# A change to a kernel

A Trainium2 kernel in raw Bass. Each change is traced through the code before it is run; then its result is given, and at the end why.

## The inputs

From the reference program:

~~~python
D_MODEL = 1024
BATCH = 1
SEQ = 1024
DEPTH = 1
DEC_BATCH = 1
DEC_SEQ = 64
PAST_LEN = 512
CHUNK = 64
Q_BLOCK = 128
D_LRU = 1024
N_LRU_HEADS = 8
LRU_HEAD = D_LRU // N_LRU_HEADS
CONV_W = 4
LRU_C = 8.0
N_HEADS = 8
N_KV_HEADS = 2
HEAD_DIM = 128
GROUP = N_HEADS // N_KV_HEADS
D_ATT = N_HEADS * HEAD_DIM
KV_DIM = N_KV_HEADS * HEAD_DIM
N_IDX_HEADS = 8
IDX_DIM = 64
TOPK_MAX = 256
D_MIX = D_LRU + D_ATT
IN_SPLITS = (D_LRU, D_LRU, D_ATT, KV_DIM, KV_DIM, D_ATT, N_IDX_HEADS * IDX_DIM, IDX_DIM, N_IDX_HEADS)
IN_OFFSETS = (1024, 2048, 3072, 3328, 3584, 4608, 5120, 5184)
D_IN = 5192
EPS = 1e-6
kernel_name = "hybrid_rglru_dsa_stream_step"
_drawn_inputs = setup_inputs
def setup_inputs(seed: int = 0) -> dict:
    key = jax.random.key(seed)
    ks = jax.random.split(key, 24)
    f32 = jnp.float32
    nrm = lambda k, s, sc: jax.random.normal(k, s, f32) * sc
    u = jax.random.uniform(ks[20], (DEPTH, D_LRU), f32, 0.9, 0.999)
    p = u ** (1.0 / LRU_C)
    lru_lambda = jnp.log(p) - jnp.log1p(-p)
    return {
        "x_prompt": nrm(ks[0], (BATCH, SEQ, D_MODEL), 1.0),
        "x_sample": nrm(ks[1], (DEC_BATCH, DEC_SEQ, D_MODEL), 1.0),
        "c_prompt": nrm(ks[2], (BATCH, D_MODEL), 1.0),
        "c_sample": nrm(ks[3], (DEC_BATCH, D_MODEL), 1.0),
        "cache_k": nrm(ks[4], (DEPTH, DEC_BATCH, PAST_LEN, N_KV_HEADS, HEAD_DIM), 1.0),
        "cache_v": nrm(ks[5], (DEPTH, DEC_BATCH, PAST_LEN, N_KV_HEADS, HEAD_DIM), 1.0),
        "cache_idx_k": nrm(ks[6], (DEPTH, DEC_BATCH, PAST_LEN, IDX_DIM), 1.0),
        "state_lru_h": nrm(ks[7], (DEPTH, DEC_BATCH, D_LRU), 0.5),
        "state_conv": nrm(ks[8], (DEPTH, DEC_BATCH, CONV_W - 1, D_LRU), 1.0),
        "w_mod": nrm(ks[9], (DEPTH, D_MODEL, 3 * D_MODEL), 0.5 * D_MODEL ** -0.5),
        "b_mod": nrm(ks[10], (DEPTH, 3 * D_MODEL), 0.02),
        "g_norm": 1.0 + nrm(ks[11], (DEPTH, D_MODEL), 0.02),
        "w_in": nrm(ks[12], (DEPTH, D_MODEL, D_IN), D_MODEL ** -0.5),
        "conv_w": nrm(ks[13], (DEPTH, CONV_W, D_LRU), CONV_W ** -0.5),
        "conv_b": nrm(ks[14], (DEPTH, D_LRU), 0.02),
        "w_r": nrm(ks[15], (DEPTH, N_LRU_HEADS, LRU_HEAD, LRU_HEAD), LRU_HEAD ** -0.5),
        "b_r": nrm(ks[16], (DEPTH, N_LRU_HEADS, LRU_HEAD), 0.02),
        "w_i": nrm(ks[17], (DEPTH, N_LRU_HEADS, LRU_HEAD, LRU_HEAD), LRU_HEAD ** -0.5),
        "b_i": nrm(ks[18], (DEPTH, N_LRU_HEADS, LRU_HEAD), 0.02),
        "lru_lambda": lru_lambda,
        "g_a": 1.0 + nrm(ks[19], (DEPTH, D_LRU), 0.02),
        "g_b": 1.0 + nrm(ks[21], (DEPTH, D_ATT), 0.02),
        "w_out": nrm(ks[22], (DEPTH, D_MIX, D_MODEL), D_MIX ** -0.5),
        "g_final": 1.0 + nrm(ks[23], (D_MODEL,), 0.02),
    }
def setup_inputs(seed=0):
    import zlib
    import numpy as np
    out = dict(_drawn_inputs(seed))
    spreads = {}
    factors = {'g_norm': 2.771, 'b_r': 8.0, 'b_i': 7.042, 'g_a': 8.0, 'g_b': 8.0, 'g_final': 2.902}
    for name, (base, spread) in spreads.items():
        noise = np.random.default_rng([zlib.crc32(name.encode()), seed]).standard_normal(out[name].shape)
        drawn = base * np.exp(spread * noise) if base else spread * noise
        out[name] = __import__('jax').numpy.asarray(drawn.astype(out[name].dtype))
    for name, factor in factors.items():
        out[name] = (out[name] * factor).astype(out[name].dtype)
    return out
~~~

## The kernel

This version passes the check below. Parts that the changes do not touch are left out, as marked.

~~~python
import concourse.bass as bass
import concourse.mybir as mybir
import numpy as np
from concourse.alu_op_type import AluOpType as ALU
F32 = mybir.dt.float32
F32R = mybir.dt.float32r
BF16 = mybir.dt.bfloat16
ACT = mybir.ActivationFunctionType
AX = mybir.AxisListType
P = 128
D = 1024
KT = D // P
T_PROMPT = 1024
T_SAMPLE = 64
S0 = T_PROMPT + 4
TP = S0 + T_SAMPLE
# ... lines 17 to 21 left out
NH, NKV, GROUP = 8, 2, 4
# ... lines 23 to 30 left out
NT = 9
# ... lines 32 to 38 left out
def tile_at(i):
    return (i * P, P) if i < NT - 1 else (S0, T_SAMPLE)
def keys_of(i):
    return (0, P * (i + 1)) if i < NT - 1 else (T_PROMPT, PAST + T_SAMPLE)
def pieces_of(i):
    n = keys_of(i)[1]
# ... lines 45 to 51 left out
def bias_at(i):
    return sum(P * (t + 1) for t in range(min(i, NT - 1)))
SCORES = score_at(NT - 1) + PAST + T_SAMPLE
# ... lines 55 to 77 stand in the diff
SHARED_ROUNDS = TOPK_S // 8
Q_ROUNDS = 13
TOPK_ROUNDS = TOPK_P // 8
def build(nc, a):
    def sem(name):
        return nc.alloc_semaphore(name)
    base = (nc.sbuf_base + 31) // 32 * 32
    def at(name, shape, dt, off):
        return nc.alloc_sbuf_tensor_at(name, shape, dt, offset=off)
# ... lines 87 to 91 left out
    class Zone:
        def __init__(self, start):
            self.start = self.end = start
        def take(self, name, shape, dt):
            t = at(name, shape, dt, self.end)
            self.end += nbytes(shape, dt)
            assert self.end <= nc.sbuf_usable_end, (name, self.end)
            return t
    keep = Zone(base)
    ident = keep.take("ident", [P, P], F32)
    ones = keep.take("ones", [P, P], F32)
# ... lines 103 to 110 left out
    ssq = keep.take("ssq", [P, 3, NT], F32)
# ... lines 112 to 121 left out
    hsq = keep.take("hsq", [P, TP], F32)
    zone_scores = keep.end
# ... lines 124 to 159 left out
    mult = z.take("mult", [P, TP], F32)
# ... lines 161 to 167 left out
    zx = Zone(zone_x)
    k_hi = zx.take("k_hi", [P, NKV, NKEY], F32R)
    k_lo = zx.take("k_lo", [P, NKV, NKEY], F32R)
    v_hi = zx.take("v_hi", [P, 13, NKV * P], F32R)
    v_lo = zx.take("v_lo", [P, 13, NKV * P], F32R)
    bias = zx.take("bias", [P, BIASES], BF16)
    zone_kv = zx.end
    z = Zone(zone_kv)
    k_raw = z.take("k_raw", [P, NKV, NKEY], F32)
    v_raw = at("v_raw", [P, 13, NKV * P], F32, zone_kv)
    z = Zone(max(z.end, zone_kv + nbytes([P, 13, 256], F32)))
    cache_k_rows = z.take("cache_k_rows", [P, 4, NKV * P], F32)
    z = Zone(zone_kv)
    pt_hi = z.take("pt_hi", [P, 2, 512], F32R)
# ... lines 182 to 192 stand in the diff
    woa_lo = z.take("woa_lo", [P, KT, D], F32R)
    q_raw = z.take("q_raw", [P, NH, P], F32)
    small = z.take("small", [P, 4, 8], F32)
    wo_raw = at("wo_raw", [P, 2, D], F32, zone_w)
    z = Zone(zone_x)
    wob_hi = z.take("wob_hi", [P, KT, D], F32R)
    wob_lo = z.take("wob_lo", [P, KT, D], F32R)
    x_res = z.take("x_res", [P, 2, D], F32)
    y_fin = z.take("y_fin", [P, 2, D], F32)
    z = Zone(zone_s)
    y_raw = z.take("y_raw", [P, 2, KT, P], F32)
    z = Zone(zone_wsplit)
    y_hi = z.take("y_hi", [P, 2, KT, P], F32R)
    y_lo = z.take("y_lo", [P, 2, KT, P], F32R)
    z = Zone(zone_scores)
    gate_rows = z.take("gate_rows", [P, 2, D], F32)
    gf_rows = z.take("gf_rows", [P, D], F32)
    acc = z.take("acc", [P, D], F32)
    ps = nc.alloc_psum_tensor("ps", [P, 8, 512], F32)
    q_s = nc.dram_tensor("q_scratch", [NH, P, TP], F32, kind="Internal").ap()
    k_s = nc.dram_tensor("k_scratch", [NKV, P, TP], F32, kind="Internal").ap()
    zb_s = nc.dram_tensor("zb_scratch", [NH, P, TP], F32, kind="Internal").ap()
    y_s = nc.dram_tensor("y_scratch", [2, KT, P, TP], F32, kind="Internal").ap()
# ... lines 216 to 218 left out
    def f32(ap):
        return ap.bitcast(F32)
# ... lines 221 to 290 left out
    ssa_ready = sem("ssa_ready")
# ... lines 292 to 298 left out
    k_hi_done = sem("k_hi_done")
    k_lo_done = sem("k_lo_done")
    v_in = sem("v_in")
# ... lines 302 to 317 stand in the diff
    mixed = sem("mixed")
    o_ready = sem("o_ready")
# ... lines 320 to 325 stand in the diff
    wo_hi_done = sem("wo_hi_done")
    wo_lo_done = sem("wo_lo_done")
# ... lines 328 to 342 left out
    def split3(k, w_part_hi, w_part_lo, x_hi, x_lo, out, first, last):
        nc.tensor.matmul(out, w_part_hi, x_hi, start=first, stop=False)
        nc.tensor.matmul(out, w_part_hi, x_lo, start=False, stop=False)
        return nc.tensor.matmul(out, w_part_lo, x_hi, start=False, stop=last)
    block = nc.Block()
    with block:
        @block.sync
        def _(sp):
# ... lines 351 to 389 left out
            sp.dma_start(a["ik_sample"].rearrange("l b t d -> (l b t) d"),
                         ikw_rows[0:T_SAMPLE, 8, 0:IDX]).then_inc(ik_out, 16)
            load_w(J_Q, QQ)
            load_w(J_Q + 1, QQ + P)
            def store_q(j, head, slot):
                sp.wait_ge(set_read, 3 * j + 3)
                sp.dma_start(q_s[bass.ds(head, 1)].rearrange("h p t -> (h p) t"), stage[:, slot, :]).then_inc(staged[slot], 16)
# ... lines 397 to 405 left out
            for m in range(4):
# ... lines 407 to 413 left out
                if m >= 1:
                    sp.wait_ge(kv_read, 3 * m)
                    sp.dma_start(kv_dst[m - 1][0], kv_rows[:, (m - 1) % 2, 0:8, :]).then_inc(kv_out[(m - 1) % 2], 16)
                    sp.dma_start(kv_dst[m - 1][1], kv_rows[0:T_SAMPLE, (m - 1) % 2, 8, :]).then_inc(kv_out[(m - 1) % 2], 16)
# ... lines 418 to 425 left out
            sp.dma_start(kv_dst[3][1], kv_rows[0:T_SAMPLE, 1, 8, :]).then_inc(kv_out[1], 16)
# ... lines 427 to 439 left out
            def store_zb(j, m, slot):
                sp.wait_ge(zb_scaled, m + 1)
                sp.dma_start(zb_s[bass.ds(m, 1)].rearrange("h p t -> (h p) t"), stage[:, slot, :]).then_inc(staged[slot], 16)
# ... lines 443 to 453 left out
            def load_values():
# ... lines 455 to 459 left out
                sp.dma_start(v_raw[0:T_SAMPLE, 12, :], a["v_sample"].rearrange(
# ... lines 461 to 468 left out
            for m in range(KT):
# ... lines 470 to 474 left out
                sp.dma_start(w_raw[:, slot, :, :], w_mod[:, :, 2 * D + P * m:2 * D + P * (m + 1)]).then_inc(w_landed[slot], 16)
# ... lines 476 to 481 left out
            def load_wo(k):
                if k < 2:
                    sp.wait_ge(gate_ready, KT)
                elif k < KT + 2:
                    sp.wait_ge(wo_lo_done, k - 1)
# ... lines 487 to 524 stand in the diff
            def load_y(e):
                t, half = e // 2, e % 2
                t0, rows_ = tile_at(t)
                if e >= 2:
                    sp.wait_ge(y_lo_done, e - 1)
                sp.dma_start(y_raw[:, e % 2, :, 0:rows_], y_s[half, :, :, t0:t0 + rows_].rearrange("k p t -> p k t")).then_inc(y_in[e % 2], 16)
            def load_x(t):
                rows_ = tile_at(t)[1]
# ... lines 533 to 535 left out
            def store_y(t):
                rows_ = tile_at(t)[1]
                sp.wait_ge(fin_done, t + 1)
# ... lines 539 to 545 stand in the diff
            load_x(0)
            load_x(1)
# ... lines 548 to 561 left out
        def _(pool):
            pool.memset(ident[:, :], 0.0).then_inc(const_zero, 1)
            pool.wait_ge(const_zero, 1)
            pool.affine_select(out=ident[:, :], in_=ident[:, :], compare_op=ALU.not_equal, fill=1.0, base=0,
                               pattern=[[-1, P]], channel_multiplier=1).then_inc(const_done, 1)
            pool.memset(ones[:, :], 1.0).then_inc(const_done, 1)
            pool.memset(x_t[:, :, T_PROMPT:S0], 0.0).then_inc(const_done, 1)
            pool.memset(hsq[:, :], 0.0).then_inc(hsq_step, 1)
# ... lines 570 to 581 left out
            def lru_step(i):
# ... lines 583 to 593 left out
                pool.tensor_tensor(hsq[:, :], hsq[:, :], mult[:, :], ALU.add).then_inc(hsq_step, 1)
            with pool.Fori(0, 8) as i:
                lru_step(i)
            def scale_zb(j, s, m, slot):
                pool.wait_ge(set_read, s * 3 + 3)
                pool.tensor_tensor(stage[:, slot, :], stage[:, slot, :],
                                   vec[:, bass.ds(m + V_GB, 1)].broadcast_to([P, TP]), ALU.mult).then_inc(zb_scaled, 1)
# ... lines 601 to 607 left out
            pool.tensor_tensor(k_lo[:, :, :], k_raw[:, :, :], f32(k_hi[:, :, :]), ALU.subtract).then_inc(k_lo_done, 1)
            pool.wait_ge(v_hi_done, 2)
# ... lines 610 to 639 stand in the diff
                pool.tensor_tensor(y_lo[:, e % 2, :, 0:rows_], y_raw[:, e % 2, :, 0:rows_],
                                   f32(y_hi[:, e % 2, :, 0:rows_]), ALU.subtract).then_inc(y_lo_done, 1)
        @block.scalar
        def _(act):
# ... lines 644 to 646 left out
            for i in range(NT):
                n = tile_at(i)[1]
# ... lines 649 to 651 left out
                nc.scalar.activation(stage[0:n, i % 2, 0:D], x_in[0:n, i, :], ACT.Square,
                                     accum_out=ssq[0:n, 0, i:i + 1]).then_inc(sq_done, 1)
# ... lines 654 to 661 left out
            for i in range(NT):
                t0, n = tile_at(i)
                act.wait_ge(xt_ready, i + 1)
                b = 2 * (i % 3)
                nc.scalar.activation(x_t[:, :, t0:t0 + n],
                                     ps[:, b:b + 2, :].rearrange("p b (k t) -> p (b k) t", t=P)[:, :, 0:n],
                                     ACT.Copy).then_inc(xt_read, 1)
            def split_w(slot, loads, s_before=None, width=P):
# ... lines 670 to 672 left out
                nc.scalar.activation(w_hi[:, slot, :, 0:width], w_raw[:, slot, :, 0:width], ACT.Copy).then_inc(w_hi_done, 1)
            split_w(0, 1, None, 72)
            split_w(1, 1)
            for k in range(KT):
                act.wait_ge(h_full, 2 * k + 2)
                nc.scalar.activation(h_hi[:, k, :], x_t[:, k, :], ACT.Copy).then_inc(h_hi_done, 1)
# ... lines 679 to 693 left out
            nc.scalar.activation(ikw_rows[:, 0:5, :], ps[:, 7, 0:360].rearrange("p (t w) -> p t w", w=72),
                                 ACT.Copy).then_inc(ik_read, 1)
            act.wait_ge(ik_t, 2)
            nc.scalar.activation(ikw_rows[:, 5:8, :], ps[:, 7, 0:216].rearrange("p (t w) -> p t w", w=72), ACT.Copy)
            nc.scalar.activation(ikw_rows[0:T_SAMPLE, 8, :], ps[0:T_SAMPLE, 7, 216:288], ACT.Copy).then_inc(ik_read, 1)
# ... lines 699 to 720 left out
            def read_rows(m):
# ... lines 722 to 728 left out
                nc.scalar.activation(kv_rows[:, slot, 0:4, :], ps[:, 6, :].rearrange("p (t w) -> p t w", w=P),
                                     ACT.Copy).then_inc(kv_read, 1)
                act.wait_ge(kv_t, 3 * m + 2)
                nc.scalar.activation(kv_rows[:, slot, 4:8, :], ps[:, 7, :].rearrange("p (t w) -> p t w", w=P),
                                     ACT.Copy).then_inc(kv_read, 1)
                act.wait_ge(kv_t, 3 * m + 3)
                nc.scalar.activation(kv_rows[0:T_SAMPLE, slot, 8, :], ps[0:T_SAMPLE, 6, 0:P], ACT.Copy).then_inc(kv_read, 1)
# ... lines 736 to 747 left out
            def lru_step(i):
# ... lines 749 to 752 left out
                nc.scalar.activation(cols[:, :].unsqueeze(2), vec[:, :].rearrange(
                    "p (v b) -> p v b", b=KT)[:, :, bass.ds(i, 1)], ACT.Copy).then_inc(cols_done, 1)
# ... lines 755 to 759 left out
                nc.scalar.activation(padded[:, S0:S0 + 3], cols[:, V_SC // 8:V_SC // 8 + 3],
                                     ACT.Copy).then_inc(pad_edge, 1)
# ... lines 762 to 766 left out
                nc.scalar.activation(gw_hi[:, :, :], gw_raw[:, :, :], ACT.Copy).then_inc(gw_hi_done, 1)
                act.wait_ge(taps, i * 3 + 4)
                nc.scalar.activation(conv_hi[:, :], conv[:, :], ACT.Copy).then_inc(conv_hi_done, 1)
# ... lines 770 to 779 left out
                nc.scalar.activation(mult[:, :], decay_t[:, :], ACT.Square).then_inc(decays, 1)
# ... lines 781 to 797 left out
            nc.scalar.activation(lasts_t[:, :], ps[0:64, 7, 0:P], ACT.Copy).then_inc(lasts_read, 1)
            act.wait_ge(k_in, 64)
            for g in range(NKV):
                act.wait_ge(ck_t, g + 1)
                nc.scalar.activation(k_raw[:, g, T_PROMPT:T_PROMPT + PAST], ps[:, 6 + g, :], ACT.Copy).then_inc(ck_read, 1)
            act.wait_ge(ck_read, 2)
            nc.scalar.activation(k_hi[:, :, :], k_raw[:, :, :], ACT.Copy).then_inc(k_hi_done, 1)
# ... lines 805 to 816 stand in the diff
            for kind, n in attention_order():
                if kind == "head":
                    i, g = PASSES[n // GROUP]
                    rows_, keys = tile_at(i)[1], keys_of(i)[1]
                    w = probs_of(n)[0:rows_, 0:keys]
# ... lines 822 to 834 stand in the diff
                    rows_, kr = tile_at(i)[1], key_tiles(i)[t][1]
                    act.wait_ge(turned, n + 1)
                    if n >= 2:
                        act.wait_ge(mixed, n - 1)
                    nc.scalar.activation(pt_hi[0:kr, n % 2, 0:GROUP * rows_], ps[0:kr, 4 + n % 2, 0:GROUP * rows_],
                                         ACT.Copy).then_inc(pt_hi_done, 1)
                elif kind == "out":
# ... lines 842 to 852 stand in the diff
            for b in range(2):
                act.wait_ge(grow_ready, b + 1)
                nc.scalar.activation(gate_rows[:, b, :].rearrange("p (c n) -> p c n", c=2), ps[:, 4 + 2 * b:6 + 2 * b, :],
                                     ACT.Copy).then_inc(grow_read, 1)
            def split_y(e):
                rows_ = tile_at(e // 2)[1]
# ... lines 859 to 861 left out
                nc.scalar.activation(y_hi[:, e % 2, :, 0:rows_], y_raw[:, e % 2, :, 0:rows_], ACT.Copy).then_inc(y_hi_done, 1)
            split_y(0)
            split_y(1)
            for t in range(NT):
                rows_ = tile_at(t)[1]
# ... lines 867 to 870 left out
                nc.scalar.activation(acc[0:rows_, :], y_fin[0:rows_, t % 2, :], ACT.Square,
                                     accum_out=ssq[0:rows_, 0, t:t + 1]).then_inc(fin_sq, 1)
# ... lines 873 to 875 left out
        def _(pe):
# ... lines 877 to 879 left out
            nc.tensor.transpose(ps[:, 7, 120:144], vrows[0:24, 1, :], ident[0:24, 0:24]).then_inc(vec_t, 1)
# ... lines 881 to 934 left out
            for i in range(NT):
                t0, n = tile_at(i)
# ... lines 937 to 948 left out
            for u, (i, h, p_) in enumerate(INDEX_UNITS):
                t0, rows_ = tile_at(i)
# ... lines 951 to 961 left out
            def turn_rows(m):
                slot = (J_K + m) % 2
                pe.wait_ge(set_read, 3 * (J_K + m) + 3)
                for part, tiles in enumerate((range(0, 4), range(4, 8), (8,))):
# ... lines 966 to 973 left out
                    for q, i in enumerate(tiles):
                        t0, n = tile_at(i)
# ... lines 976 to 1003 left out
            for i in range(NT):
                t0, n = tile_at(i)
                x = nc.tensor.matmul(ps[0:n, 6, 2 * i:2 * i + 2], hsq[:, t0:t0 + n], ones[:, 0:2], start=True, stop=True)
            x.then_inc(ssa_ready, 1)
            pe.wait_ge(lru, 56)
            nc.tensor.transpose(ps[0:64, 7, 0:P], lasts[:, :, :].rearrange("p v b -> p (v b)"), ident[:, :]).then_inc(lasts_ready, 1)
            pe.wait_ge(ck_in, 16)
            for g in range(NKV):
                pe.wait_ge(ssa_read if g == 0 else lasts_read, 1)
                for t in range(4):
                    x = nc.tensor.transpose(ps[:, 6 + g, P * t:P * (t + 1)], cache_k_rows[:, t, P * g:P * (g + 1)], ident[:, :])
                x.then_inc(ck_t, 1)
            pe.wait_ge(ck_read, 2)
            for m in range(KT):
# ... lines 1018 to 1020 left out
                    x = nc.tensor.matmul(ps[:, 7, 2 * m:2 * m + 2], w_raw[:, slot, k, :], silc[:, k, :],
                                         start=(k == 0), stop=(k == KT - 1))
# ... lines 1023 to 1038 stand in the diff
                if kind == "head":
                    p_ = n // GROUP
                    i, g = PASSES[p_]
# ... lines 1042 to 1049 stand in the diff
                        off, w = 512 * q, min(512, keys - 512 * q)
                        cols = slice(k0 + off, k0 + off + w)
                        x = split3(0, q_hi[:, h, 0:rows_], q_lo[:, h, 0:rows_], k_hi[:, g, cols], k_lo[:, g, cols],
                                   ps[0:rows_, 2 * (n % 2) + q, 0:w], True, True)
                    x.then_inc(qk_ready, 1)
                elif kind == "turn":
# ... lines 1056 to 1067 stand in the diff
                    i, g = PASSES[p_]
                    rows_ = tile_at(i)[1]
# ... lines 1070 to 1089 stand in the diff
                                         src[:, P * k:P * (k + 1)], start=True, stop=True)
                x.then_inc(grow_ready, 1)
            for e in range(2 * NT):
                t, half = e // 2, e % 2
                rows_ = tile_at(t)[1]
# ... lines 1095 to 1100 stand in the diff
                if e in (2, 3):
                    pe.wait_ge(grow_read, e - 1)
                if e >= 4:
                    pe.wait_ge(out_step, 4 * (t - 1))
                for k in range(KT):
                    for q in range(2):
                        cols = slice(512 * q, 512 * (q + 1))
# ... lines 1108 to 1111 left out
        def _(dve):
            V = nc.vector
            V.memset(ssq[:, :, :], 1.0).then_inc(init_done, 1)
# ... lines 1115 to 1117 left out
            def inv_rms(n, src, dst, rows_=P, cols=slice(0, NT)):
                v, q, t = norm_v[0:rows_, cols], norm_q[0:rows_, cols], norm_t[0:rows_, cols]
                src, dst = src[0:rows_, cols], dst[0:rows_, cols]
                V.tensor_scalar(v, src, 1.0 / D, EPS, ALU.mult, ALU.add).then_inc(rs_step, 1)
                dve.wait_ge(rs_sqrt, n + 1)
                V.reciprocal(dst, q).then_inc(rs_step, 1)
# ... lines 1124 to 1128 left out
                V.tensor_scalar(t, t, -0.5, 1.5, ALU.mult, ALU.add).then_inc(rs_step, 1)
# ... lines 1130 to 1138 left out
            steps = [0]
            def soft_next(ins):
                steps[0] += 1
                ins.then_inc(soft_step, 1)
                dve.wait_ge(soft_step, steps[0])
# ... lines 1144 to 1157 left out
            V.tensor_tensor(mod[:, :, :], ps[:, 6, 0:32].rearrange("p (m b) -> p m b", b=2),
                            vec[:, 0:16].unsqueeze(2).broadcast_to([P, 16, 2]), ALU.add).then_inc(mod_step, 1)
            dve.wait_ge(mod_step, 1)
            V.scalar_tensor_tensor(shiftscale[:, :, :], mod[:, 8:16, :], 1.0,
                                   vec[:, V_GN:V_GN + 8].unsqueeze(2).broadcast_to([P, 8, 2]),
                                   ALU.add, ALU.mult).then_inc(mod_step, 1)
# ... lines 1164 to 1169 left out
            for k in range(KT):
                for b, cols in ((0, slice(0, S0)), (1, slice(S0, TP))):
                    V.tensor_scalar(x_t[:, k, cols], x_t[:, k, cols], shiftscale[:, k, b:b + 1], mod[:, k, b:b + 1],
                                    ALU.mult, ALU.add).then_inc(h_full, 1)
# ... lines 1174 to 1190 left out
            V.tensor_scalar(iw[0:T_SAMPLE, 8, :], ikw_rows[0:T_SAMPLE, 8, IDX:72], IW_SCALE, None, ALU.mult).then_inc(iw_done, 1)
# ... lines 1192 to 1238 left out
            def lru_step(i):
# ... lines 1240 to 1244 left out
                for j in range(1, 4):
                    V.scalar_tensor_tensor(conv[:, :], padded[:, j:j + TP], col(V_CW + 8 * j), conv[:, :],
                                           ALU.mult, ALU.add).then_inc(taps, 1)
# ... lines 1248 to 1250 left out
                V.scalar_tensor_tensor(mult[:, :], mult[:, :], 1.0, tanh_t[:, :], ALU.add, ALU.mult).then_inc(mult_sq, 1)
# ... lines 1252 to 1261 left out
                V.tensor_tensor_scan(hidden[:, :], decay_t[:, :], mult[:, :], 0.0, ALU.mult, ALU.add).then_inc(lru, 1)
# ... lines 1263 to 1274 left out
            dve.wait_ge(ssa_ready, 1)
            V.tensor_copy(ssq[:, 1, 0:8], ps[:, 6, 0:16:2]).then_inc(out_small, 1)
            V.tensor_copy(ssq[0:T_SAMPLE, 1, 8:9], ps[0:T_SAMPLE, 6, 16:17]).then_inc(ssa_read, 1)
            dve.wait_ge(out_small, 1)
            dve.wait_ge(ssa_read, 1)
            inv_rms(1, ssq[:, 1, :], rstd[:, 1, :])
# ... lines 1281 to 1292 left out
            V.tensor_scalar(bias[0:T_SAMPLE, bias_at(8):], scores[0:T_SAMPLE, score_at(8):], TAKEN, BIAS,
                            ALU.not_equal, ALU.mult).then_inc(bias_done, 1)
            dve.wait_ge(bias_done, 5)
            dve.wait_ge(gate_ready, KT)
            V.tensor_tensor(gate_cols[:, :, :], ps[:, 7, 0:16].rearrange("p (m b) -> p m b", b=2),
# ... lines 1298 to 1312 stand in the diff
                    p_ = n // GROUP
                    i, g = PASSES[p_]
                    rows_, keys = tile_at(i)[1], keys_of(i)[1]
                    dve.wait_ge(qk_ready, n + 1)
                    if n >= 8:
                        dve.wait_ge(turned, TURNS_UPTO[p_ - 2])
# ... lines 1319 to 1321 left out
                    V.tensor_tensor_reduce(probs_of(n)[0:rows_, 0:keys], src, bias[0:rows_, bias_at(i):bias_at(i) + keys],
                                           1.0, NEG, ALU.add, ALU.max, small[0:rows_, 0, c:c + 1]).then_inc(logits, 1)
                    dve.wait_ge(logits, n + 1)
                    V.tensor_scalar(small[0:rows_, 1, c:c + 1], small[0:rows_, 0, c:c + 1], -SM_SCALE, None,
                                    ALU.mult).then_inc(max_neg, 1)
                    for u in waiting:
                        invert(u)
# ... lines 1329 to 1339 stand in the diff
                elif kind == "out":
# ... lines 1341 to 1356 stand in the diff
            for b in range(2):
                dst = acc if b == 0 else y_fin[:, 0, :]
                for k in range(KT):
                    V.tensor_scalar(dst[:, P * k:P * (k + 1)], ident[:, :], gate_cols[:, k, b:b + 1], None,
                                    ALU.mult).then_inc(diag_done, 1)
            for k in range(KT):
                dve.wait_ge(wo_hi_done, KT + k + 1)
                V.tensor_tensor(wob_lo[:, k, :], wo_raw[:, k % 2, :], f32(wob_hi[:, k, :]), ALU.subtract).then_inc(wob_lo_done, 1)
            dve.wait_ge(gf_in, 16)
            dve.wait_ge(grow_read, 2)
            for t in range(NT):
                rows_ = tile_at(t)[1]
                r = slice(0, rows_)
# ... lines 1370 to 1378 left out
                V.scalar_tensor_tensor(acc[r, :], banks(2 * t + 1), rstd[r, 2, t:t + 1], acc[r, :],
                                       ALU.mult, ALU.add).then_inc(out_step, 1)
# ... lines 1381 to 1386 left out
                V.tensor_tensor(y, acc[r, :], x_res[r, t % 2, :], ALU.add).then_inc(out_step, 1)
# ... lines 1388 to 1390 left out
TURNS_UPTO = [sum(len(key_tiles(i)) for i, _ in PASSES[:p + 1]) for p in range(len(PASSES))]
# ... lines 1392 to 1413 left out
~~~

## The check

Each version is built for the chip and then run in the instruction-level simulator with its race detector on. The run must end, and the outputs must be finite and agree with the reference within bounds. A version can fail by a data race, a semaphore race, a deadlock, NaN or inf, wrong values, a read of memory that it has not written, or a refusal by the build. The simulator fills memory that was never written with NaN and refuses most reads of bytes that still belong to an earlier tile.

## Change 1, to the kernel above

~~~diff
--- before.py
+++ after.py
@@ -55,23 +55,29 @@
 BIASES = bias_at(NT - 1) + PAST + T_SAMPLE
 INDEX_TILES = (7, 6, 5, 4, 3, 2, 8)
 INDEX_UNITS = [(i, h, p) for i in INDEX_TILES for h in range(NH) for p in range(len(pieces_of(i)))]
-PASSES = [(i, g) for i in (7, 6, 5, 4, 3, 2, 1, 0, 8) for g in range(NKV)]
+PASSES = [(i, g) for i in (0, 1, 8, 2, 3, 4, 5, 6, 7) for g in range(NKV)]
 def key_tiles(i):
     k0, n = keys_of(i)
     return [(k0 + P * t, min(P, n - P * t)) for t in range((n + P - 1) // P)]
 def attention_order():
-    steps = [("head", u) for u in range(GROUP)]
+    steps = [("head", u) for u in range(GROUP)] + [("turn", 0)]
     x = 0
     for a, (i, g) in enumerate(PASSES):
         kts = len(key_tiles(i))
-        heads = list(range(GROUP * (a + 1), GROUP * (a + 2))) if a + 1 < len(PASSES) else []
+        more = a + 1 < len(PASSES)
+        heads = [("head", u) for u in range(GROUP * (a + 1), GROUP * (a + 2))] if more else []
+        at_once = -(-GROUP // max(1, kts - 3))
         for t in range(kts):
-            steps.append(("turn", x + t))
-            due = len(heads) if t == kts - 1 else max(0, GROUP * (t + 1) // kts - (GROUP - len(heads)))
-            for _ in range(min(due, len(heads))):
-                steps.append(("head", heads.pop(0)))
-            steps.append(("mix", x + t))
-        x += kts
+            last = t == kts - 1
+            if last:
+                steps += heads
+                heads = []
+            if more or not last:
+                steps.append(("turn", x + 1))
+            steps.append(("mix", x))
+            x += 1
+            steps += heads[:at_once]
+            heads = heads[at_once:]
         steps.append(("out", a))
     return steps
 TURNS = [(a, t) for a, (i, g) in enumerate(PASSES) for t in range(len(key_tiles(i)))]
@@ -182,11 +188,14 @@
     pt_lo = z.take("pt_lo", [P, 2, 512], F32R)
     q_hi = z.take("q_hi", [P, NH, P], F32R)
     q_lo = z.take("q_lo", [P, NH, P], F32R)
+    diag_b = z.take("diag_b", [P, 4, P], F32)
     z = Zone(zone_s)
     silu_zb = z.take("silu_zb", [P, NH, P], F32)
     y_b = z.take("y_b", [P, 512], F32)
     o_sq = z.take("o_sq", [P, 512], F32)
-    probs_a = at("probs_a", [P, 4, D], F32, zone_scores)
+    z = Zone(zone_scores)
+    probs_a = z.take("probs_a", [P, 4, D], F32)
+    diag_a = z.take("diag_a", [P, 4, P], F32)
     probs_b = at("probs_b", [P, 4, D], F32, zone_wsplit)
     z = Zone(zone_h)
     woa_hi = z.take("woa_hi", [P, KT, D], F32R)
@@ -302,16 +311,16 @@
     v_hi_done = sem("v_hi_done")
     v_lo_done = sem("v_lo_done")
     bias_done = sem("bias_done")
-    q_in = sem("q_in")
+    q_in = [sem(f"q_in{i}") for i in range(2)]
     q_hi_done = sem("q_hi_done")
     q_lo_done = sem("q_lo_done")
-    zb_in = sem("zb_in")
+    zb_in = [sem(f"zb_in{i}") for i in range(2)]
     qk_ready = sem("qk_ready")
     logits = sem("logits")
     max_neg = sem("max_neg")
     exp_done = sem("exp_done")
     inv_done = sem("inv_done")
-    probs_done = sem("probs_done")
+    diag_ready = sem("diag_ready")
     turned = sem("turned")
     pt_hi_done = sem("pt_hi_done")
     pt_lo_done = sem("pt_lo_done")
@@ -320,6 +329,7 @@
     o_sq_done = sem("o_sq_done")
     yb_done = sem("yb_done")
     yb_out = sem("yb_out")
+    osum = sem("osum")
     ssb_ready = sem("ssb_ready")
     ssb_read = sem("ssb_read")
     wo_in = [sem(f"wo_in{i}") for i in range(2)]
@@ -487,38 +497,43 @@
                 else:
                     sp.wait_ge(wob_lo_done, k - KT - 1)
                 sp.dma_start(wo_raw[:, k % 2, :], w_out[k]).then_inc(wo_in[k % 2], 16)
-            def load_q(n):
-                i = PASSES[2 * n][0]
+            def load_q(p_):
+                i, g = PASSES[p_]
                 t0, rows_ = tile_at(i)
-                if n == 0:
+                if p_ == 0:
                     sp.wait_ge(v_lo_done, 2)
                     for s in range(2):
                         sp.wait_ge(staged[s], 16 * 9)
-                else:
-                    sp.wait_ge(q_lo_done, n)
-                sp.dma_start(q_raw[:, :, 0:rows_], q_s[:, :, t0:t0 + rows_].rearrange("h p t -> p h t")).then_inc(q_in, 16)
-            def load_zb(n):
-                i = PASSES[2 * n][0]
+                if p_ >= 2:
+                    sp.wait_ge(q_lo_done, p_ - 1)
+                heads = slice(GROUP * g, GROUP * (g + 1))
+                sp.dma_start(q_raw[:, heads, 0:rows_],
+                             q_s[heads, :, t0:t0 + rows_].rearrange("h p t -> p h t")).then_inc(q_in[g], 16)
+            def load_zb(p_):
+                i, g = PASSES[p_]
                 t0, rows_ = tile_at(i)
-                if n >= 1:
-                    sp.wait_ge(yb_done, 2 * n)
-                sp.dma_start(silu_zb[:, :, 0:rows_], zb_s[:, :, t0:t0 + rows_].rearrange("h p t -> p h t")).then_inc(zb_in, 16)
+                if p_ >= 2:
+                    sp.wait_ge(yb_done, p_ - 1)
+                heads = slice(GROUP * g, GROUP * (g + 1))
+                sp.dma_start(silu_zb[:, heads, 0:rows_],
+                             zb_s[heads, :, t0:t0 + rows_].rearrange("h p t -> p h t")).then_inc(zb_in[g], 16)
+            load_q(0)
+            load_q(1)
+            load_zb(0)
+            load_zb(1)
             load_wo(0)
             load_wo(1)
-            load_q(0)
-            load_zb(0)
             for p_, (i, g) in enumerate(PASSES):
-                n = p_ // 2
                 t0, rows_ = tile_at(i)
-                if g == 0 and n + 1 < NT:
-                    load_q(n + 1)
-                if 2 <= p_ + 2 < KT:
+                if p_ + 2 < len(PASSES):
+                    load_q(p_ + 2)
+                if p_ + 2 < KT:
                     load_wo(p_ + 2)
                 sp.wait_ge(yb_done, p_ + 1)
                 sp.dma_start(y_s[1, GROUP * g:GROUP * (g + 1), :, t0:t0 + rows_].rearrange("h p t -> p h t"),
                              y_b[:, 0:GROUP * rows_].rearrange("p (h t) -> p h t", h=GROUP)).then_inc(yb_out, 16)
-                if g == 1 and n + 1 < NT:
-                    load_zb(n + 1)
+                if p_ + 2 < len(PASSES):
+                    load_zb(p_ + 2)
             for k in range(KT, 2 * KT):
                 load_wo(k)
             sp.dma_start(gf_rows[:, :], a["g_final"].rearrange("(b d) -> b d", b=1).broadcast_to([P, D])).then_inc(gf_in, 16)
@@ -539,7 +554,7 @@
                 sp.dma_start(row_slice(y_rows, t), y_fin[0:rows_, t % 2, :]).then_inc(y_out[t % 2], 16)
             sp.wait_ge(ya_out, 128)
             sp.wait_ge(yb_out, 16 * len(PASSES))
-            sp.wait_ge(ssb_ready, len(PASSES))
+            sp.wait_ge(osum, 3 * len(PASSES) + 1)
             sp.wait_ge(mixed, len(TURNS))
             for e in range(2):
                 load_y(e)
@@ -610,30 +625,33 @@
             pool.tensor_tensor(v_lo[:, 0:12, :], v_raw[:, 0:12, :], f32(v_hi[:, 0:12, :]), ALU.subtract).then_inc(v_lo_done, 1)
             pool.tensor_tensor(v_lo[0:T_SAMPLE, 12, :], v_raw[0:T_SAMPLE, 12, :],
                                f32(v_hi[0:T_SAMPLE, 12, :]), ALU.subtract).then_inc(v_lo_done, 1)
-            def probs_of(u):
-                return probs_a[:, u % 8, :] if u % 8 < 4 else probs_b[:, u % 8 - 4, :]
-            def split_q(n):
-                rows_ = tile_at(PASSES[2 * n][0])[1]
-                pool.wait_ge(q_hi_done, n + 1)
-                pool.tensor_tensor(q_lo[:, :, 0:rows_], q_raw[:, :, 0:rows_], f32(q_hi[:, :, 0:rows_]),
+            def split_q(p_):
+                i, g = PASSES[p_]
+                rows_ = tile_at(i)[1]
+                heads = slice(GROUP * g, GROUP * (g + 1))
+                pool.wait_ge(q_hi_done, p_ + 1)
+                pool.tensor_tensor(q_lo[:, heads, 0:rows_], q_raw[:, heads, 0:rows_], f32(q_hi[:, heads, 0:rows_]),
                                    ALU.subtract).then_inc(q_lo_done, 1)
             split_q(0)
-            for u in range(GROUP * len(PASSES)):
-                p_ = u // GROUP
-                i, g = PASSES[p_]
-                n = keys_of(i)[1]
-                rows_ = tile_at(i)[1]
-                pool.wait_ge(inv_done, u + 1)
-                w = probs_of(u)[0:rows_, 0:n]
-                pool.tensor_tensor(w, w, small[0:rows_, 3, u % 8:u % 8 + 1].broadcast_to([rows_, n]),
-                                   ALU.mult).then_inc(probs_done, 1)
-                if u % GROUP == GROUP - 1:
-                    if g == 1 and p_ // 2 + 1 < NT:
-                        split_q(p_ // 2 + 1)
-                    if p_ < KT:
+            pool.wait_ge(ssa_ready, 1)
+            pool.memset(hsq[:, :], 0.0).then_inc(osum, 1)
+            for kind, n in attention_order():
+                if kind == "head":
+                    p_ = n // GROUP
+                    if n % GROUP == 0 and p_ + 1 < len(PASSES):
+                        split_q(p_ + 1)
+                    if n % GROUP == GROUP - 1 and p_ < KT:
                         pool.wait_ge(wo_hi_done, p_ + 1)
                         pool.tensor_tensor(woa_lo[:, p_, :], wo_raw[:, p_ % 2, :], f32(woa_hi[:, p_, :]),
                                            ALU.subtract).then_inc(wo_lo_done, 1)
+                elif kind == "out":
+                    t0, r = tile_at(PASSES[n][0])
+                    pool.wait_ge(o_sq_done, n + 1)
+                    pool.tensor_tensor(o_sq[:, 0:2 * r], o_sq[:, 0:2 * r], o_sq[:, 2 * r:4 * r], ALU.add).then_inc(osum, 1)
+                    pool.wait_ge(osum, 3 * n + 2)
+                    pool.tensor_tensor(o_sq[:, 0:r], o_sq[:, 0:r], o_sq[:, r:2 * r], ALU.add).then_inc(osum, 1)
+                    pool.wait_ge(osum, 3 * n + 3)
+                    pool.tensor_tensor(hsq[:, t0:t0 + r], hsq[:, t0:t0 + r], o_sq[:, 0:r], ALU.add).then_inc(osum, 1)
             for e in range(2 * NT):
                 rows_ = tile_at(e // 2)[1]
                 pool.wait_ge(y_hi_done, e + 1)
@@ -805,12 +823,14 @@
             act.wait_ge(v_in, 48)
             nc.scalar.activation(v_hi[:, 0:12, :], v_raw[:, 0:12, :], ACT.Copy).then_inc(v_hi_done, 1)
             nc.scalar.activation(v_hi[0:T_SAMPLE, 12, :], v_raw[0:T_SAMPLE, 12, :], ACT.Copy).then_inc(v_hi_done, 1)
-            def split_q(n):
-                rows_ = tile_at(PASSES[2 * n][0])[1]
-                act.wait_ge(q_in, 16 * (n + 1))
-                if n >= 1:
-                    act.wait_ge(qk_ready, 8 * n)
-                nc.scalar.activation(q_hi[:, :, 0:rows_], q_raw[:, :, 0:rows_], ACT.Copy).then_inc(q_hi_done, 1)
+            def split_q(p_):
+                i, g = PASSES[p_]
+                rows_ = tile_at(i)[1]
+                heads = slice(GROUP * g, GROUP * (g + 1))
+                act.wait_ge(q_in[g], 16 * (p_ // 2 + 1))
+                if p_ >= 2:
+                    act.wait_ge(qk_ready, GROUP * (p_ - 1))
+                nc.scalar.activation(q_hi[:, heads, 0:rows_], q_raw[:, heads, 0:rows_], ACT.Copy).then_inc(q_hi_done, 1)
             def probs_of(u):
                 return probs_a[:, u % 8, :] if u % 8 < 4 else probs_b[:, u % 8 - 4, :]
             split_q(0)
@@ -822,13 +842,12 @@
                     act.wait_ge(max_neg, n + 1)
                     nc.scalar.activation(w, w, ACT.Exp, bias=small[0:rows_, 1, n % 8:n % 8 + 1], scale=SM_SCALE,
                                          accum_out=small[0:rows_, 2, n % 8:n % 8 + 1]).then_inc(exp_done, 1)
-                    if n % GROUP == GROUP - 1:
-                        p_ = n // GROUP
-                        if g == 1 and p_ // 2 + 1 < NT:
-                            split_q(p_ // 2 + 1)
-                        if p_ < KT:
-                            act.wait_ge(wo_in[p_ % 2], 16 * (p_ // 2 + 1))
-                            nc.scalar.activation(woa_hi[:, p_, :], wo_raw[:, p_ % 2, :], ACT.Copy).then_inc(wo_hi_done, 1)
+                    p_ = n // GROUP
+                    if n % GROUP == 0 and p_ + 1 < len(PASSES):
+                        split_q(p_ + 1)
+                    if n % GROUP == GROUP - 1 and p_ < KT:
+                        act.wait_ge(wo_in[p_ % 2], 16 * (p_ // 2 + 1))
+                        nc.scalar.activation(woa_hi[:, p_, :], wo_raw[:, p_ % 2, :], ACT.Copy).then_inc(wo_hi_done, 1)
                 elif kind == "turn":
                     p_, t = TURNS[n]
                     i = PASSES[p_][0]
@@ -842,11 +861,11 @@
                     rows_ = tile_at(PASSES[n][0])[1]
                     act.wait_ge(mixed, TURNS_UPTO[n])
                     if n >= 1:
-                        act.wait_ge(ssb_ready, n)
-                    nc.scalar.activation(o_sq[:, 0:GROUP * rows_], ps[:, 6, 0:GROUP * rows_], ACT.Square).then_inc(o_sq_done, 1)
+                        act.wait_ge(osum, 3 * n + 1)
+                    nc.scalar.activation(o_sq[:, 0:GROUP * rows_], ps[:, 6 + n % 2, 0:GROUP * rows_], ACT.Square).then_inc(o_sq_done, 1)
             root(2)
             act.wait_ge(pt_lo_done, len(TURNS))
-            act.wait_ge(q_lo_done, NT)
+            act.wait_ge(q_lo_done, len(PASSES))
             for k in range(KT, 2 * KT):
                 act.wait_ge(wo_in[k % 2], 16 * (k // 2 + 1))
                 nc.scalar.activation(wob_hi[:, k - KT, :], wo_raw[:, k % 2, :], ACT.Copy).then_inc(wo_hi_done, 1)
@@ -1023,16 +1042,8 @@
                 x.then_inc(gate_ready, 1)
             def probs_of(u):
                 return probs_a[:, u % 8, :] if u % 8 < 4 else probs_b[:, u % 8 - 4, :]
-            def square_sums(p_):
-                i, g = PASSES[p_]
-                rows_ = tile_at(i)[1]
-                pe.wait_ge(o_sq_done, p_ + 1)
-                if g == 0 and p_ >= 2:
-                    pe.wait_ge(ssb_read, p_ // 2)
-                for h in range(GROUP):
-                    x = nc.tensor.matmul(ps[0:rows_, 7, 0:2], o_sq[:, rows_ * h:rows_ * (h + 1)], ones[:, 0:2],
-                                         start=(g == 0 and h == 0), stop=(g == 1 and h == GROUP - 1))
-                x.then_inc(ssb_ready, 1)
+            def diag_of(u):
+                return diag_a[:, u % 8, :] if u % 8 < 4 else diag_b[:, u % 8 - 4, :]
             pe.wait_ge(gate_read, 1)
             pe.wait_ge(k_lo_done, 1)
             for kind, n in attention_order():
@@ -1042,8 +1053,8 @@
                     rows_ = tile_at(i)[1]
                     k0, keys = keys_of(i)
                     h = n % 8
-                    if h == 0:
-                        pe.wait_ge(q_lo_done, p_ // 2 + 1)
+                    if n % GROUP == 0:
+                        pe.wait_ge(q_lo_done, p_ + 1)
                     if n >= 2:
                         pe.wait_ge(logits, n - 1)
                     for q in range((keys + 511) // 512):
@@ -1056,12 +1067,14 @@
                     p_, t = TURNS[n]
                     i = PASSES[p_][0]
                     rows_, kr = tile_at(i)[1], key_tiles(i)[t][1]
-                    pe.wait_ge(probs_done, GROUP * (p_ + 1))
+                    pe.wait_ge(diag_ready, GROUP * (p_ + 1))
                     if n >= 2:
                         pe.wait_ge(pt_lo_done, n - 1)
                     for h in range(GROUP):
-                        x = nc.tensor.transpose(ps[0:kr, 4 + n % 2, rows_ * h:rows_ * (h + 1)],
-                                                probs_of(GROUP * p_ + h)[0:rows_, P * t:P * t + kr], ident[0:rows_, 0:rows_])
+                        u = GROUP * p_ + h
+                        x = nc.tensor.matmul(ps[0:kr, 4 + n % 2, rows_ * h:rows_ * (h + 1)],
+                                             probs_of(u)[0:rows_, P * t:P * t + kr], diag_of(u)[0:rows_, 0:rows_],
+                                             start=True, stop=True)
                     x.then_inc(turned, 1)
                 elif kind == "mix":
                     p_, t = TURNS[n]
@@ -1070,20 +1083,22 @@
                     key, kr = key_tiles(i)[t]
                     if n == 0:
                         pe.wait_ge(v_lo_done, 2)
-                    if t == 0 and p_ >= 1:
-                        square_sums(p_ - 1)
-                        pe.wait_ge(yb_done, p_)
+                    if t == 0 and p_ >= 2:
+                        pe.wait_ge(yb_done, p_ - 1)
                     pe.wait_ge(pt_lo_done, n + 1)
                     kt, cols = key // P, slice(P * g, P * (g + 1))
                     split3(0, v_hi[0:kr, kt, cols], v_lo[0:kr, kt, cols], pt_hi[0:kr, n % 2, 0:GROUP * rows_],
-                           pt_lo[0:kr, n % 2, 0:GROUP * rows_], ps[:, 6, 0:GROUP * rows_],
+                           pt_lo[0:kr, n % 2, 0:GROUP * rows_], ps[:, 6 + p_ % 2, 0:GROUP * rows_],
                            t == 0, t == len(key_tiles(i)) - 1).then_inc(mixed, 1)
-            square_sums(len(PASSES) - 1)
+            pe.wait_ge(osum, 3 * len(PASSES) + 1)
+            for i in range(NT):
+                t0, n = tile_at(i)
+                x = nc.tensor.matmul(ps[0:n, 0, 2 * i:2 * i + 2], hsq[:, t0:t0 + n], ones[:, 0:2], start=True, stop=True)
+            x.then_inc(ssb_ready, 1)
             for b in range(2):
                 pe.wait_ge(diag_done, 8 * (b + 1))
                 src = acc if b == 0 else y_fin[:, 0, :]
                 if b == 1:
-                    pe.wait_ge(ssb_read, NT)
                     pe.wait_ge(yb_done, len(PASSES))
                 for k in range(KT):
                     x = nc.tensor.matmul(ps[:, 4 + 2 * b + k // 4, P * (k % 4):P * (k % 4 + 1)], ones[:, :],
@@ -1095,6 +1110,7 @@
                 wh, wl = (woa_hi, woa_lo) if half == 0 else (wob_hi, wob_lo)
                 pe.wait_ge(y_lo_done, e + 1)
                 if e == 0:
+                    pe.wait_ge(ssb_read, 2)
                     pe.wait_ge(wo_lo_done, KT)
                 if e == 1:
                     pe.wait_ge(wob_lo_done, KT)
@@ -1298,15 +1314,15 @@
                             vec[:, V_GATE:V_GATE + 8].unsqueeze(2).broadcast_to([P, 8, 2]), ALU.add).then_inc(gate_read, 1)
             def probs_of(u):
                 return probs_a[:, u % 8, :] if u % 8 < 4 else probs_b[:, u % 8 - 4, :]
+            def diag_of(u):
+                return diag_a[:, u % 8, :] if u % 8 < 4 else diag_b[:, u % 8 - 4, :]
             def invert(u):
-                rows_ = tile_at(PASSES[u // GROUP][0])[1]
+                r = tile_at(PASSES[u // GROUP][0])[1]
                 dve.wait_ge(exp_done, u + 1)
-                V.reciprocal(small[0:rows_, 3, u % 8:u % 8 + 1], small[0:rows_, 2, u % 8:u % 8 + 1]).then_inc(inv_done, 1)
-            def read_ssb(n):
-                i = PASSES[2 * n][0]
-                rows_ = tile_at(i)[1]
-                dve.wait_ge(ssb_ready, 2 * n + 2)
-                V.tensor_copy(ssq[0:rows_, 2, i:i + 1], ps[0:rows_, 7, 0:1]).then_inc(ssb_read, 1)
+                V.reciprocal(small[0:r, 3, u % 8:u % 8 + 1], small[0:r, 2, u % 8:u % 8 + 1]).then_inc(inv_done, 1)
+                dve.wait_ge(inv_done, u + 1)
+                V.tensor_scalar(diag_of(u)[0:r, 0:r], ident[0:r, 0:r], small[0:r, 3, u % 8:u % 8 + 1], None,
+                                ALU.mult).then_inc(diag_ready, 1)
             waiting = []
             for kind, n in attention_order():
                 if kind == "head":
@@ -1329,11 +1345,11 @@
                     waiting = [n]
                 elif kind == "turn":
                     p_, t = TURNS[n]
+                    i = PASSES[p_][0]
+                    rows_, kr = tile_at(i)[1], key_tiles(i)[t][1]
                     for u in waiting:
                         invert(u)
                     waiting = []
-                    i = PASSES[p_][0]
-                    rows_, kr = tile_at(i)[1], key_tiles(i)[t][1]
                     dve.wait_ge(pt_hi_done, n + 1)
                     V.tensor_tensor(pt_lo[0:kr, n % 2, 0:GROUP * rows_], ps[0:kr, 4 + n % 2, 0:GROUP * rows_],
                                     f32(pt_hi[0:kr, n % 2, 0:GROUP * rows_]), ALU.subtract).then_inc(pt_lo_done, 1)
@@ -1341,16 +1357,16 @@
                     i, g = PASSES[n]
                     rows_ = tile_at(i)[1]
                     dve.wait_ge(o_sq_done, n + 1)
-                    dve.wait_ge(zb_in, 16 * (n // 2 + 1))
+                    dve.wait_ge(zb_in[g], 16 * (n // 2 + 1))
                     if n >= 1:
                         dve.wait_ge(yb_out, 16 * n)
                     V.tensor_tensor(y_b[:, 0:GROUP * rows_].rearrange("p (h t) -> p h t", h=GROUP),
-                                    ps[:, 6, 0:GROUP * rows_].rearrange("p (h t) -> p h t", h=GROUP),
+                                    ps[:, 6 + n % 2, 0:GROUP * rows_].rearrange("p (h t) -> p h t", h=GROUP),
                                     silu_zb[:, GROUP * g:GROUP * (g + 1), 0:rows_], ALU.mult).then_inc(yb_done, 1)
-                    if g == 0 and n >= 2:
-                        read_ssb(n // 2 - 1)
-            read_ssb(NT - 1)
-            dve.wait_ge(ssb_read, NT)
+            dve.wait_ge(ssb_ready, 1)
+            V.tensor_copy(ssq[:, 2, 0:8], ps[:, 0, 0:16:2]).then_inc(ssb_read, 1)
+            V.tensor_copy(ssq[0:T_SAMPLE, 2, 8:9], ps[0:T_SAMPLE, 0, 16:17]).then_inc(ssb_read, 1)
+            dve.wait_ge(ssb_read, 2)
             inv_rms(2, ssq[:, 2, :], rstd[:, 2, :])
             dve.wait_ge(turned, len(TURNS))
             dve.wait_ge(mixed, len(TURNS))
~~~

### Trace

1. The hunks, in order.
- `PASSES`: tiles now run 0, 1, 8, 2..7. `attention_order` emits turn x+1 before mix x.
- Memory: `diag_b` follows `q_lo`; `diag_a` follows `probs_a`.
- Semaphores: `q_in` and `zb_in` become pairs, `probs_done` becomes `diag_ready`, and `osum` is added.
- SP: `load_q` and `load_zb` work per pass on half the heads and come before `load_wo(0)`. The late wait is `osum` at 3·18+1 = 55.
- Pool: normalisation is gone, `split_q` runs per pass, and `o_sq` is folded into `hsq`.
- ACT: `split_q` per pass; `Square` reads bank 6+n%2.
- PE: a turn is a matmul against a diagonal, mixes alternate banks 6 and 7, and the final sums go to bank 0.
- DVE: `invert` also builds the diagonal, outs read bank 6+n%2, and sums are read once.

2. Order by hand. Start: heads 0..3, turn 0. a=0 (kts 1): heads 4..7, turn 1, mix 0, out 0. a=1: heads 8..11, turn 2, mix 1, out 1. a=2 (tile 1, kts 2, at_once 4): turn 3, mix 2, heads 12..15, turn 4, mix 3, out 2. Tile 8 (kts 5): at_once 2, heads after the first two mixes. Tile 7 (kts 8): at_once 1. In the last pass the final t has `more` false, so no turn beyond the list is emitted. Every head of pass a+1 precedes its first turn, and every turn and mix appears once.

3. Does the look-ahead lock the pt slots? PE turn n waits `pt_lo_done` n-1, covering turn n-2. ACT turn n waits `mixed` n-1, covering mixes 0..n-2; mix n-2 precedes turn n on PE. For n=2: mix 0 needs `pt_lo_done` 1, from DVE's turn 0, already passed. No cycle, and pt slots and banks 4/5 are free when rewritten.

4. Does a turn wait on a diagonal DVE has not built? PE turn 1 waits `diag_ready` 8. Head 7 sits in `waiting`, and DVE's turn step runs `for u in waiting: invert(u)` before `dve.wait_ge(pt_hi_done, n + 1)`. A turn always follows the last head of a pass before any wait on that pass's turns. `invert` waits `inv_done` u+1 between reciprocal and `tensor_scalar`, which the Trainium skill's VectorE page requires for a pointer scalar just written. This closes.

5. Slot reuse, 8 deep: head 8 writes probs slot 0 after `turned` >= `TURNS_UPTO[0]` = 1, all turns of pass 0. `diag_of(8)` is written later by the same engine, after the same wait. For pass p the wait covers passes 0..p-2. PE sees exp's result through `exp_done` to DVE to `diag_ready`.

6. Turn arithmetic: the TensorE page gives lhsT.T @ rhs. lhsT `probs[rows, kr]`, rhs `diag[rows, rows]` produce [kr, rows], each column scaled by its query's reciprocal. All operands are F32 in SBUF, output in PSUM. Four `start=True` writes land on disjoint columns and none accumulates, so cleared bits lose nothing. For tile 8, K=64 and the last kr is 64; readers use the same 0:kr. The other diagonal entries are ident's zeros times a finite reciprocal.

7. Q loads. `load_q(2)` waits `q_lo_done` 1, so `q_raw` half 0 has been read by both splits. `split_q(2)` on ACT waits `q_in[0]` 32 and `qk_ready` 4, so the pass 0 heads no longer read `q_hi` or `q_lo`. Pool waits `q_hi_done` 3. Middle: ACT at head 4(a+1) needs `load_q(a+2)`, issued in SP trip a after `yb_done` a, given by out a-1, earlier on every engine. Last: pass 17 heads ask no further split; `q_lo_done` ends at 18. One load per semaphore is in flight, as the DMA page wants.

8. Weights. ACT head 3 waits `wo_in[0]` 16, from `load_wo(0)`. `load_wo(2)` in trip 0 waits `wo_lo_done` 1, given by Pool at head 3. Head 11 needs `wo_in[0]` 32, from that load. No cycle. Pool's and ACT's step orders agree.

9. Does moving `load_q(0)` ahead of the `gate_ready` wait expose `q_raw` or `silu_zb`? The loads still wait `v_lo_done` 2 and both `staged` at 144. Pool reaches `v_lo` after the LRU loop and after `k_hi`, which waits `ck_read` 2, after PE's `lru` 56. What is dropped is only the gate matmuls, reading `w_raw` and `silc`; `w_raw` is guarded by `load_wo`. The layout lines are left out, but `q_raw` is not placed with `wo_raw` at `zone_w`. Nothing printed conflicts.

10. `zb`: `load_zb(p)` waits `yb_done` p-1, so out p-2, the last reader of that half, is done. DVE out n waits `zb_in[g]` 16(n//2+1). `y_b` is protected by `yb_out` 16n.

11. `osum`: memset gives 1, after `ssa_ready`, so PE's earlier `hsq` reads are over. Out n: first add after `o_sq_done`, second at 3n+2, third at 3n+3, ending at 3n+4. The first `hsq` add is past the memset because 2 already requires it. ACT's next `Square` waits 3n+1, covering all adds of n-1. `o_sq` is h-major, so folding 4r to 2r to r sums heads; both g add into the same columns. For r=64 widths are 256, 128, 64.

12. Banks 6/7. Mix t=0 of pass 2 waits `yb_done` 1: out 0 has been read by DVE, which itself waited `o_sq_done`. ACT and DVE therefore do not meet in one bank. At the start bank 7 holds gate sums, released by `gate_read`, and bank 6 by `ck_read`. Each accumulation group has its bank alone.

13. Bank 0 sums: PE waits `osum` 55, which through o_sq, mix, turn and diag follows the last logits read. Two columns per tile, each a complete matmul, so bit clearing is harmless. DVE copies even columns 0..14 and column 16 for 64 rows; `ssb_read` reaches 2, and PE waits it before e=0 writes bank 0. Gate rows in banks 4/5 wait `diag_done` after DVE's `turned` and `mixed`; 6/7 also wait `yb_done` 18.

14. Memory. `diag_b` occupies zone_kv+16384..18432, past `v_raw` (13312) and over `cache_k_rows` (to 17408), whose transposes finished before `ck_read`. zone_kv is zone_x+62592 (12800·2+13312·2+10368, NKEY taken as 1600), so it ends at zone_x+81024, inside the 81920 that `y_fin` already spans. `y_fin` slot 1 is written after `turned` and `mixed`. `diag_a` ends at zone_scores+18432, past `acc`'s end at 16384; it can overlay old scores, which DVE finishes by `bias_done` 5. `y_raw` covers `o_sq`, and SP waits `osum` 55.

15. Tiles 0 and 1 need their bias earlier now. Who writes those is left out; DVE waits `bias_done` 5 and holds all attention behind it, so nothing printed shows them missing.

16. No fault was found. The riskiest new access is the matmul reading `diag_of(u)` in recycled slots, closed by `pe.wait_ge(diag_ready, GROUP * (p_ + 1))` and DVE's wait on `turned`. The residual risk is in unseen layout and bias lines. The forecast is a pass.

Verdict before the run: it passes the check (chance of passing: 86 in 100).

### Result

The version passed the check.

## Why change 1 passed

A near version failed with a data race:

~~~text
PsumBankConflict: PSUM bank conflict (core 0): DVE READ(ps) and the earlier Activation READ(ps) both use PSUM bank 6, partitions 0-31, and nothing orders them: the earlier instruction is Activation instruction #448 and engine DVE is only synchronized with Activation instructions through #447.
Prior Instruction I-1761 : ACT Activation wait:S[mixed]>=1 out=[dt.float32@o_sq_118_set:[[512, 128], [1, 512]]] in=[dt.float32@ps_set+3072:[[4096, 128], [1, 512]], 0, 1, 0] func=ActivationFunctionType.Square  update:S[o_sq_done]++1
[cut]
~~~

From that version to this one:

~~~diff
--- before.py
+++ after.py
@@ -1085,5 +1085,4 @@
                         pe.wait_ge(v_lo_done, 2)
                     if t == 0 and p_ >= 2:
-                        pe.wait_ge(o_sq_done, p_ - 1)
                         pe.wait_ge(yb_done, p_ - 1)
                     pe.wait_ge(pt_lo_done, n + 1)
@@ -1358,5 +1357,5 @@
                     i, g = PASSES[n]
                     rows_ = tile_at(i)[1]
-                    dve.wait_ge(mixed, TURNS_UPTO[n])
+                    dve.wait_ge(o_sq_done, n + 1)
                     dve.wait_ge(zb_in[g], 16 * (n // 2 + 1))
                     if n >= 1:
~~~

The likeliest place to break was the PSUM bank that holds a pass's output. After the last mix of pass n, two engines read bank 6 + n % 2: ACT with `ACT.Square` into `o_sq`, and DVE with the multiply by `silu_zb` into `y_b`. The PSUM page says any two engines on one bank and quadrant collide, reads against reads included.

The line that keeps them apart is `dve.wait_ge(o_sq_done, n + 1)`: DVE starts only once the Square of the same pass has completed.

The near version had `dve.wait_ge(mixed, TURNS_UPTO[n])` there. Both readers were then released by the same mix, and its PE wait on `o_sq_done` came only before a later mix into the bank, so it ordered nothing between them. The message names ACT's Square (I-1761, `wait:S[mixed]>=1`, reading `ps_set+3072`) and a DVE read of bank 6, partitions 0-31. The DVE instruction itself is cut; the multiply of out 0 is the likely one.

In the passing version PE's single wait `pe.wait_ge(yb_done, p_ - 1)` also covers the Square, because `yb_done` follows `o_sq_done` on DVE. The rule comes from both the skill page and the message.

The trace in hindsight. Step 12 decided it: it names the ACT and DVE reads and closes them with DVE's wait on `o_sq_done`. Step 16 ranked another place, the recycled diagonal slots, as riskiest; the near version broke at step 12's place instead.

Step 8's counts hold: head 3 is pass 0 and waits `wo_in[0]` 16, and head 11 is pass 2, where p_ // 2 + 1 = 2 gives 32. 

Steps 9, 14 and 15 rested partly on left-out lines: the zone layout, NKEY taken as 1600, and the bias writes. The pass settles those for the simulator; a chip run is not run.

To carry over. When a change moves an accumulator to alternating PSUM banks and two engines read each finished bank, check that one reader waits on the other reader's completion, not merely on the matmul both follow.
